# A change to a kernel

A Trainium2 kernel in Tile. Each change is traced through the code before it is run; then its result is given, and at the end why.

## The inputs

From the reference program:

~~~python
D_MODEL = 1024
BATCH = 1
SEQ = 256
DEPTH = 2
N_HEADS = 8
N_KV_HEADS = 2
HEAD_DIM = 64
ATTN_WIDTH = N_HEADS * HEAD_DIM
KV_WIDTH = N_KV_HEADS * HEAD_DIM
WINDOW = 128
ROT_DIM = HEAD_DIM // 4
ROPE_THETA = 500000.0
HGRN_HEADS = 4
HGRN_HEAD_DIM = 128
HGRN_WIDTH = HGRN_HEADS * HGRN_HEAD_DIM
CHUNK = 64
NORM_EPS = 1e-6
MASK_VALUE = -1e30
SPLITS = (ATTN_WIDTH, KV_WIDTH, KV_WIDTH, ATTN_WIDTH,
          HGRN_WIDTH, HGRN_WIDTH, HGRN_WIDTH, HGRN_WIDTH,
          D_MODEL, D_MODEL)
IN_WIDTH = 2 * ATTN_WIDTH + 2 * KV_WIDTH + 4 * HGRN_WIDTH + 2 * D_MODEL
DEPTH_2 = 1
N_ATT_HEADS = 8
ATT_WIDTH = N_ATT_HEADS * HEAD_DIM
Q_BLOCK = 128
CONV_WIDTH = 512
CONV_K = 3
N_GROUPS = 4
EXPERTS_PER_GROUP = 4
N_EXPERTS = N_GROUPS * EXPERTS_PER_GROUP
TOP_K_IN_GROUP = 2
D_EXPERT = 256
PLE_DIM = 256
EPS = 1e-6
NEG_INF = -1e30
PROJ_SIZES = (ATT_WIDTH, ATT_WIDTH, ATT_WIDTH, N_ATT_HEADS,
              CONV_WIDTH, CONV_WIDTH, CONV_WIDTH, D_MODEL, D_MODEL)
def setup_inputs(seed=0):
    out = dict(first_inputs(seed))
    for name, value in second_inputs(seed + 1).items():
        if name != "x":
            out[name + "_2"] = value
    return out
def setup_inputs(seed=0):
    import zlib
    import numpy as np
    out = dict(_drawn_inputs(seed))
    spreads = {}
    factors = {'attn_sinks': 8.0,
     'lb_logits': 6.515,
     'q_norm_g_2': 3.968,
     'k_norm_g_2': 4.785,
     'b_rg_2': 3.176,
     'b_re_2': 21.435,
     'ple_norm_g_2': 6.364}
    for name, (base, spread) in spreads.items():
        noise = np.random.default_rng([zlib.crc32(name.encode()), seed]).standard_normal(out[name].shape)
        drawn = base * np.exp(spread * noise) if base else spread * noise
        out[name] = __import__('jax').numpy.asarray(drawn.astype(out[name].dtype))
    for name, factor in factors.items():
        out[name] = (out[name] * factor).astype(out[name].dtype)
    return out
~~~

## The kernel

This version passes the check below. Parts that the changes do not touch are left out, as marked.

~~~python
from contextlib import ExitStack, contextmanager
from collections import deque
import numpy as np
import concourse.bass as bass
import concourse.tile as tile
from concourse import mybir
F32 = mybir.dt.float32
F32R = mybir.dt.float32r
I32 = mybir.dt.int32
AF = mybir.ActivationFunctionType
OP = mybir.AluOpType
AX = mybir.AxisListType
PSUM = bass.MemoryType.PSUM
SEQ = 256
DM = 1024
KT = DM // 128
EPS = 1e-6
NEG = -1e30
LEVELS = (1, 2, 4, 8, 16, 32)
NL = len(LEVELS)
NG, EG = 4, 4
NE = NG * EG
NP = NE // 2
CAP = 64
ENGINES = (mybir.EngineType.PE, mybir.EngineType.DVE, mybir.EngineType.Activation, mybir.EngineType.Pool, mybir.EngineType.SP)
# ... lines 26 to 28 left out
    cols, at = [], {}
    def put(name, arr):
        arr = np.asarray(arr, np.float32).reshape(128, -1)
        at[name] = (sum(c.shape[1] for c in cols), arr.shape[1])
        cols.append(arr)
# ... lines 34 to 49 left out
    def __init__(self):
        self.parts, self.units, self.off = [], [], 0
    def add(self, tag, arr):
        arr = np.ascontiguousarray(arr).reshape(128, -1)
        self.units.append((tag, self.off, arr.shape[1]))
        self.parts.append(arr.reshape(-1))
        self.off += arr.size
    def rows(self, tag, m):
        k, n = m.shape
        per = min(2048 // n, k // 128)
        m = m.reshape(k // (128 * per), per, 128, n).transpose(0, 2, 1, 3)
        for u in m:
            self.add(tag, u)
    def cols(self, tag, m):
        k, n = m.shape
        w = 1024 // (k // 128)
        m = m.reshape(k // 128, 128, n // (2 * w), 2, w).transpose(2, 1, 3, 0, 4)
        for u in m:
            self.add(tag, u)
# ... lines 69 to 116 left out
def ahead(g, n):
    tc = g.tc
    tc.cur_priority -= n
    g.off += n
    yield
    g.off -= n
    tc.cur_priority += n
def build(tc, h, units, at, n_keep, out):
    nc = tc.nc
    es = ExitStack()
    with es:
        g = Ctx()
        g.nc, g.tc, g.h, g.at = nc, tc, h, at
        g.off = 0
        g.wp = es.enter_context(tc.tile_pool(name="weights", bufs=1))
        g.keep = es.enter_context(tc.tile_pool(name="keep", bufs=1))
        g.acc = es.enter_context(tc.tile_pool(name="acc", bufs=4, space=PSUM))
        g.sm = es.enter_context(tc.tile_pool(name="sm", bufs=4, space=PSUM))
        g.units = units
        g.mid = es.enter_context(tc.tile_pool(name="mid", bufs=1))
        g.nt4 = 27
        start(g, n_keep)
        with tc.tile_pool(name="first", bufs=1) as pool:
            g.p = pool
            last = second_mix(g, *first_block(g))
        with tc.tile_pool(name="moe", bufs=1, reuse_waits="tile") as pool:
            g.p = pool
            ple_out(g, out, moe(g, last))
def bcast(ap, n=128):
    return bass.AP(tensor=ap.tensor, offset=ap.offset, ap=[[0, n]] + [list(x) for x in ap.ap])
class Stream:
    RAW = 3
# ... lines 149 to 155 left out
        self.bufs, self.slack = 9, 0
        self.behind = ()
# ... lines 158 to 166 left out
    def give(self, *kinds):
        g = self.g
        self.room.extend(kinds)
        while self.room and (self.order or self.early):
# ... lines 171 to 179 left out
            else:
                if kind == "t8":
                    t = t8(g, "wx8", F32, (128, 2048))
                else:
                    t = g.wp.tile([128, 2080], F32, tag="raw", name="raw", bufs=3)
# ... lines 185 to 189 left out
    def queue(self, out, src):
        with self.g.tc.issue_after(self.issued.ins) if self.issued is not None else ExitStack():
            self.issued = self.g.nc.sync.dma_start(out=out, in_=src)
    def plain(self, tag, n):
        i = self.used
        assert self.g.units[i][0] == tag
        self.used += 1
        return [x.rearrange("p (k c) -> p k c", c=n) for x in self.pieces.pop(i)]
    def refill(self):
        done = [i for i in sorted(self.kinds) if i < self.used]
        self.give(*(k for k in map(self.kinds.pop, done) if k != "t8"))
        if self.loaded >= self.plain1:
# ... lines 202 to 208 left out
            if self.behind:
                self.prepare(2 * self.plain1 + min(self.spare["t4"], 2 * self.spare["raw"], self.cap))
    def after(self, *ins):
        self.behind = [i.ins for i in ins]
    def load(self, upto):
        g = self.g
        while self.loaded < min(upto, len(g.units) if self.used > self.plain0 else self.plain0):
            tag, off, w = g.units[self.loaded]
            t = g.wp.tile([128, 2080], F32, tag="raw", name="raw", bufs=3)
# ... lines 218 to 226 left out
    def prepare(self, upto):
        g = self.g
        while self.split < min(upto, self.limit, self.low + self.bufs):
# ... lines 230 to 236 left out
            with ahead(g, -10), ExitStack() as es:
                for ins in self.behind:
                    es.enter_context(g.tc.issue_after(ins))
                a = g.nc.scalar.copy(hi[:, :w], raw)
                b = g.nc.vector.tensor_sub(lo[:, :w], raw, hi[:, :w].bitcast(F32))
# ... lines 242 to 246 left out
    def pump(self):
        if self.split < self.low + self.bufs - self.slack:
            self.prepare(self.split + 1)
    def take(self, tag, n):
        i = self.taken
        assert self.g.units[i // 2][0] == tag, (tag, self.g.units[i // 2])
        self.taken += 1
        self.prepare(i + 1)
        hi, lo, w = self.half[i]
        v = lambda t: t[:, :w].rearrange("p (k c) -> p k c", c=n)
        return i, v(hi), v(lo)
    def free(self, i):
        self.done.add(i)
        del self.half[i]
        while self.low in self.done:
            self.low += 1
WAIT = object()
class Lazy:
    def __init__(self, make):
        self.make, self.tile = make, None
    def __call__(self):
        if self.tile is None:
            self.tile = self.make()
        return self.tile
class Act:
    def __init__(self, hi, lo, have=()):
        self.hi, self.lo, self.have = hi, lo, set(have)
class Filler:
    def __init__(self, g):
        self.g = g
        self.q = deque()
    def add(self, gen):
        self.q.append(gen)
        return gen
    def fill(self, n):
        with ahead(self.g, -self.g.off):
            return self.fill_now(n)
    def fill_now(self, n):
        done = 0
        while done < n and self.q:
            try:
                if next(self.q[0]) is WAIT:
                    break
                done += 1
                self.g.st.pump()
            except StopIteration:
                self.q.popleft()
        return done
    def until(self, gen):
        while gen in self.q:
            before = len(self.q)
            assert self.fill(1) or len(self.q) < before
    def all(self):
        self.fill(1 << 30)
        assert not self.q
def mm3(g, out, wl, wr, first, last):
    nc = g.nc
    (ah, al), (bh, bl) = wl, wr
    nc.tensor.matmul(out, ah, bh, start=first, stop=False)
    nc.tensor.matmul(out, ah, bl, start=False, stop=False)
    nc.tensor.matmul(out, al, bh, start=False, stop=last)
def rows_job(g, specs, act, n, nk=KT, per=None, tile_first=False):
# ... lines 309 to 311 left out
    def part(t, ps, j, hi, lo):
        s = slice(t * 128, (t + 1) * 128)
        for k in range(per):
            kk = j * per + k
            mm3(g, ps[:, :n], (hT[:, kk, s], lT[:, kk, s]), (hi[:, k], lo[:, k]), kk == 0, kk == nk - 1)
    if tile_first:
        held = {}
        for t in range(2):
            for tag, evac in specs:
                ps = g.acc.tile([128, 512], F32, tag="acc", name="acc")
                for j in range(nh):
                    while t not in act.have:
                        yield WAIT
                    if t == 0:
# ... lines 326 to 330 left out
                    if j == nh - 1:
                        with ahead(g, -10):
                            evac(t, ps)
                    yield
    else:
        for tag, evac in specs:
            while len(act.have) < 2:
                yield WAIT
            ps = [g.acc.tile([128, 512], F32, tag="acc", name="acc") for _ in range(2)]
            for jj in range(0, nh, 2):
                held = {}
                for t in range(2):
                    for j in range(jj, min(jj + 2, nh)):
# ... lines 344 to 349 left out
                        if j == nh - 1:
                            with ahead(g, -10):
                                evac(t, ps[t])
                        yield
def cols_job(g, tag, act, ncol, evac, nk=KT):
# ... lines 355 to 359 left out
    for c in range(ncol // 128):
        if c % 2 == 0:
            ps = g.acc.tile([128, 2, 256], F32, tag="acc", name="acc")
# ... lines 363 to 373 left out
        if c % 2:
            with ahead(g, -10):
                evac(c // 2, ps)
        yield
def start(g, n_keep):
# ... lines 379 to 381 left out
    g.x = [g.keep.tile([128, DM], F32, name=f"x{t}") for t in range(2)]
    g.const = g.keep.tile([128, n_keep], F32, name="const")
# ... lines 384 to 386 left out
    def c(name, n=0):
        o, k = g.at[name]
        return g.const[:, o:o + (n or k)]
    g.c = c
    g.half = g.keep.tile([128, 8], F32, name="half")
# ... lines 392 to 395 left out
def warm_up(g, n):
    ps = g.sm.tile([128, 512], F32, tag="s", name="warm")
    for i in range(n):
        g.nc.tensor.matmul(ps[:, 0:256], g.zero[:, 0:128], g.zero, start=True, stop=True)
def rsqrt_mean(g, out, ss, n, scale=1.0, eps=EPS):
    nc = g.nc
    nc.vector.tensor_scalar(out, ss, scale / n, eps * scale, op0=OP.mult, op1=OP.add)
    nc.gpsimd.tensor_tensor(out, out, g.half[:, :out.shape[-1]], op=OP.pow)
class MeanRoot:
    def __init__(self, g, x, scr, scale=1.0):
        self.g, self.x, self.scr, self.scale = g, x, scr, scale
        self.ss = g.p.tile([128, 2], F32, tag="ss", name="ss", bufs=2)
    def half(self, c):
        s = slice(c * 512, (c + 1) * 512)
        self.g.nc.scalar.activation(self.scr[:, s], self.x[:, s], AF.Square, accum_out=self.ss[:, c:c + 1])
    def end(self):
        g, ss = self.g, self.ss
        r = g.p.tile([128, 1], F32, tag="rs", name="rs", bufs=2)
        g.nc.vector.tensor_add(r, ss[:, 0:1], ss[:, 1:2])
        rsqrt_mean(g, r, r, DM, self.scale)
        return r
def norm_scale(g, x, wb, h, r, behind=None):
    nc = g.nc
    with g.tc.issue_after(behind.ins) if behind is not None else ExitStack():
        for c in range(2):
            s = slice(c * 512, (c + 1) * 512)
            nc.vector.scalar_tensor_tensor(h[:, s], x[:, s], r, wb[:, s], op0=OP.mult, op1=OP.mult)
def double_norm(g, x, wf, wb):
    nc = g.nc
    y, h = t4(g, "y", shape=(128, DM)), t4(g, "h", shape=(128, DM))
    m = MeanRoot(g, x, h)
    ss = g.p.tile([128, 2], F32, tag="ss2", name="ss2")
# ... lines 428 to 433 left out
    q = g.p.tile([128, 1], F32, tag="rs2", name="rs2")
    nc.vector.tensor_add(q, ss[:, 0:1], ss[:, 1:2])
    for _ in range(2):
# ... lines 437 to 439 left out
    for c in range(2):
        s = slice(c * 512, (c + 1) * 512)
        nc.vector.scalar_tensor_tensor(h[:, s], y[:, s], q, wb[:, s], op0=OP.mult, op1=OP.mult)
        nc.scalar.activation(x[:, s], y[:, s], AF.Copy, scale=r)
    return h
def split_to(g, hi, lo, src):
    return g.nc.scalar.copy(hi, src), g.nc.vector.tensor_sub(lo, src, hi.bitcast(F32))
def transpose_split(g, src, dst, t, b0, nb):
    nc = g.nc
    s = slice(t * 128, (t + 1) * 128)
    for b in range(b0, nb, 4):
        ps = g.sm.tile([128, 4, 128], F32, tag="s", name="tr")
        for k in range(4):
            nc.tensor.transpose(ps[:, k], src[:, (b + k) * 128:(b + k + 1) * 128], g.c("ident"))
        last = split_to(g, dst.hi[:, b:b + 4, s], dst.lo[:, b:b + 4, s], ps)
    if nb == dst.hi.shape[1]:
        dst.have.add(t)
    return last
def normed(g, wb, hT, before):
    fl = g.fl
    h = [None] * 2
    mr = [None] * 2
    def squares(t):
        h[t] = t4(g, "h", shape=(128, DM))
        mr[t] = MeanRoot(g, g.x[t], h[t])
        for c in range(2):
            mr[t].half(c)
    def rest(t, fill, behind=None):
        norm_scale(g, g.x[t], wb, h[t], mr[t].end(), behind)
        for b in (0, 4):
            if fill:
                fl.fill((4 if b else 6) if t else 3)
            last = transpose_split(g, h[t], hT, t, b, b + 4)
        return last
    if before is None:
        for t in range(2):
            squares(t)
# ... lines 477 to 488 left out
def load_row(g, tag, src, n=DM):
    t = g.p.tile([128, n], F32, tag=tag, name=tag, bufs=g.nwb if tag == "wb" else 1)
    g.nc.sync.dma_start(out=t, in_=bcast(src))
    return t
def first_setup(g):
    nc, h, p = g.nc, g.h, g.p
    n = g.at["ident"][1]
    nc.sync.dma_start(out=g.const[:, n:], in_=h["const"][:, n:g.const.shape[1]])
    o1 = g.at["masks"][0]
    e1 = o1 + g.at["masks"][1]
    g.masks = p.tile([128, NL, 128], F32, name="masks")
    nc.sync.dma_start(out=g.masks, in_=h["const"][:, o1:e1].rearrange("p (l t) -> p l t", t=128))
    g.hw = [load_row(g, f"hw{l}", h["hgrn_norm_w"][l], 128) for l in range(2)]
    g.sinks = [load_row(g, f"sinks{l}", h["attn_sinks"][l], 8) for l in range(2)]
def rope_tables(g):
    nc, h, k = g.nc, g.h, g.p
    pos = k.tile([128, 2], I32, name="pos")
    nc.sync.dma_start(out=pos, in_=h["positions"][0].rearrange("(t p) -> p t", p=128))
    freq = k.tile([128, 8], F32, name="freq")
# ... lines 508 to 510 left out
    posf = k.tile([128, 2], F32, name="posf")
    nc.vector.tensor_copy(posf, pos)
    ang = k.tile([128, 2, 2, 8], F32, name="ang")
    n = k.tile([128, 2, 8], F32, name="turns")
# ... lines 515 to 520 left out
    for c in (6.28125, 0.0019350051879882812, None):
        c = float(np.float32(rest)) if c is None else c
        nc.vector.scalar_tensor_tensor(si, n, -c, si, op0=OP.mult, op1=OP.add)
        rest -= c
# ... lines 525 to 531 left out
def t2(g, name, dt=F32, shape=(128, 512)):
    return g.p.tile(list(shape), dt, tag="t2", name=name, bufs=g.nt2)
def t4(g, name, dt=F32, shape=(128, 4, 256)):
    return g.mid.tile(list(shape), dt, tag="t4", name=name, bufs=g.nt4)
class Pair:
    def __init__(self, g, name, dt=F32):
        self.lazy = Lazy(lambda: t4(g, name, dt, (128, 2, 512)))
    def __getitem__(self, t):
        return self.lazy()[:, t]
def t8(g, name, dt=F32, shape=(128, 8, 256)):
    return g.mid.tile(list(shape), dt, tag="t8", name=name, bufs=4)
def silu2(g, out, x, scr):
    g.nc.scalar.activation(scr, x, AF.Tanh, scale=0.5)
    g.nc.vector.scalar_tensor_tensor(out, scr, 1.0, x, op0=OP.add, op1=OP.mult)
def first_block(g):
    nc, h, p, fl = g.nc, g.h, g.p, g.fl
    g.nt2, g.nwb = 4, 2
    wb = load_row(g, "wb", h["norm_w"][0])
    nc.sync.dma_start(out=g.x[1], in_=h["x"][0, 128:256, :])
    last = None
    for l in range(2):
        last = first_layer(g, l, wb, last)
        wb = load_row(g, "wb", h["norm_w"][1] if l == 0 else h["final_norm_w"])
    return last, wb
def lower_bound(g):
    nc, h, p = g.nc, g.h, g.p
    e = t2(g, "lbe", shape=(128, 4, 128))[0:4, 0:2]
    m = g.lbr = p.tile([4, 128], F32, name="lbr")
# ... lines 560 to 569 left out
def spread_bound(g):
    nc = g.nc
    both = Pair(g, "lb")
    ps = g.sm.tile([128, 4, 128], F32, tag="s", name="lbp")
    for a in range(4):
        nc.tensor.matmul(ps[:, a], g.c("ident")[0:4, a:a + 1].to_broadcast([4, 128]), g.lbr, start=True, stop=True)
    ps = ps.rearrange("p a d -> p (a d)")
    nc.scalar.copy(both[0], ps)
    nc.vector.tensor_scalar(both[1], ps, -1.0, 1.0, op0=OP.mult, op1=OP.add)
    return both[0], both[1]
def first_layer(g, l, wb, last):
# ... lines 581 to 586 left out
    def evac_f(t, ps):
        nc.scalar.activation(sg[t], ps, AF.Sigmoid)
        nc.scalar.activation(kin[t], ps, AF.Sigmoid, scale=-1.0)
        if l:
            nc.vector.tensor_mul(sg[t], sg[t], oml)
            nc.vector.tensor_add(sg[t], sg[t], lb)
            nc.vector.tensor_mul(kin[t], kin[t], oml)
    def evac_qh(c, ps):
        s = qh()[:, 2 * c:2 * c + 2]
        silu2(g, s, ps, s)
    def evac_i(t, ps):
        nc.scalar.copy(v[t], ps)
    qk, va = {}, {}
    def evac_q(t, ps):
        qk[t] = p.tile([128, 10, 64], F32, tag="qk", name="qk", bufs=2)
        o = qk[t][:, 0:8, :].rearrange("p (j g) d -> p g j d", g=2)
        nc.scalar.activation(o, ps.rearrange("p (g j d) -> p g j d", g=2, d=64), AF.Copy, scale=0.125)
    def evac_kv(t, ps):
        va[t] = p.tile([128, 128], F32, tag="va", name="va", bufs=2)
        nc.scalar.copy(qk[t][:, 8:10, :], ps[:, 0:128].rearrange("p (g d) -> p g d", g=2))
        nc.scalar.copy(va[t], ps[:, 128:256])
    def evac_g(t, ps):
        silu2(g, gs[t], ps, gs[t])
        nc.vector.scalar_tensor_tensor(
            gs[t].rearrange("p (a d) -> p a d", d=128), gs[t].rearrange("p (a d) -> p a d", d=128), 0.5,
            g.hw[l].unsqueeze(1).to_broadcast([128, 4, 128]), op0=OP.mult, op1=OP.mult)
    zT = Lazy(lambda: t4(g, "zT"))
    def evac_z(c, ps):
        s = zT()[:, 2 * c:2 * c + 2]
        silu2(g, s, ps, s)
    gate = {w: [Pair(g, "gate") for _ in range(2)] for w in "ab"}
    def evac_gate(which):
        def f(c, ps):
            s = gate[which][c // 2][c % 2].rearrange("p (c t) -> p c t", c=2)
            nc.scalar.activation(s, ps, AF.Tanh, scale=0.5)
        return f
    if l:
        jf = fl.add(rows_job(g, [("f", evac_f), ("i", evac_i)], hT, 512, tile_first=True))
    else:
        jf = fl.add(rows_job(g, [("f", evac_f), ("i", evac_i)], hT, 512))
    jqh = fl.add(cols_job(g, "qh", hT, 512, evac_qh))
# ... lines 628 to 634 left out
    fl.add(cols_job(g, "ga", hT, 1024, evac_gate("a")))
    end = normed(g, wb, hT, last)
    if l == 0:
        with g.tc.issue_after(end[0].ins), g.tc.issue_after(end[1].ins):
            rope_tables(g)
    fl.until(jf)
# ... lines 641 to 643 left out
    g.st.bufs, g.st.slack = 6, 1
    bT.hi, bT.lo = t4(g, "bTh", F32R), t4(g, "bTl", F32R)
    fl.until(jqh)
    with ahead(g, 20):
        hgrn(g, l, sg, kin, qh(), v, gs, bT, jg)
    fl.until(jkv)
    aT = attention(g, l, qk, va, zT, jz)
    g.st.bufs, g.st.slack = 8, 0
# ... lines 652 to 654 left out
def gate_of(gate, which, c):
    return gate[which][c // 2][c % 2].rearrange("p (c t) -> p c t", c=2)
def evac_b(g, gate):
    def f(c, ps):
        s = gate_of(gate, "b", c)
        g.nc.vector.scalar_tensor_tensor(s, s, 1.0, ps, op0=OP.add, op1=OP.mult)
    return f
def merge(g, aT, gate):
    nc, fl = g.nc, g.fl
    g.mT = Act(t8(g, "mTh", F32R), t8(g, "mTl", F32R))
    def evac_a(c, ps):
        s, m = gate_of(gate, "a", c), gate_of(gate, "b", c)
        nc.vector.scalar_tensor_tensor(s, s, 1.0, ps, op0=OP.add, op1=OP.mult)
        nc.vector.tensor_add(m, m, s)
        hi, lo = (x[:, 2 * c:2 * c + 2] for x in (g.mT.hi, g.mT.lo))
        nc.scalar.activation(hi, m, AF.Copy, scale=0.5)
        nc.vector.scalar_tensor_tensor(lo, m, 0.5, hi.bitcast(F32), op0=OP.mult, op1=OP.subtract)
    fl.add(cols_job(g, "upa", aT, 1024, evac_a, nk=4))
    fl.all()
def out_job(g, tag, order, held):
    nc = g.nc
    hT, lT = g.mT.hi, g.mT.lo
    for c, ts in order:
        ps = {t: g.acc.tile([128, 512], F32, tag="acc", name="acc") for t in ts}
        for j in range(4):
            for t in ts:
                if (c, j) not in held:
                    held[c, j] = [g.st.take(tag, 512), 0]
                i, hi, lo = held[c, j][0]
# ... lines 684 to 690 left out
                if j == 3:
                    c2 = slice(c * 512, (c + 1) * 512)
                    nc.vector.tensor_add(g.x[t][:, c2], g.x[t][:, c2], ps[t])
                yield
def project_out(g, tag, mixed=False):
    held = {}
    g.st.bufs, g.st.slack = 9, 0
    g.fl.all()
    if mixed:
        first, last = [(0, (0, 1)), (1, (0,))], [(1, (1,))]
    else:
        first, last = [(0, (0,)), (1, (0,))], [(0, (1,)), (1, (1,))]
    g.fl.add(out_job(g, tag, first, held))
    g.fl.all()
    return g.fl.add(out_job(g, tag, last, held))
def hgrn(g, l, f, kin, qh, v, gs, bT, jg):
    nc, p, fl = g.nc, g.p, g.fl
    FK, QA = t8(g, "FK"), t8(g, "QA")
    F, K, Q = FK[:, 0:4], FK[:, 4:8], QA[:, 0:4]
    A = QA[:, 4:8].rearrange("p j (t k) -> p (j t) k", t=2)
    for src, dst, name in ((f, F, "fTp"), (kin, K, "kTp")):
        for t in range(2):
            ps = g.sm.tile([128, 4, 128], F32, tag="s", name=name)
# ... lines 714 to 718 left out
    for t in range(2):
        ts = slice(t * 128, (t + 1) * 128)
        ps = g.sm.tile([128, 4, 128], F32, tag="s", name="sc")
# ... lines 722 to 724 left out
    halves = lambda ap, w: ap.rearrange("p a (n s b) -> p a n s b", s=2, b=w)
    cut = lambda ap: ap[:, :, :, 0] if ap.shape[-1] == 1 else ap
    T = F
    t_all, at = t2(g, "T"), 0
    T2 = t2(g, "T2", shape=(128, 4, 128))
    for i, w in enumerate(LEVELS):
        ps = g.sm.tile([128, 8, 64], F32, tag="s", name="sc")
# ... lines 732 to 739 left out
        for x, s in ((k1, 1), (q2, 0)):
            d = tv[:, :, :, s]
            nc.vector.tensor_mul(x, x, d if w == 1 else d.unsqueeze(3).to_broadcast([128, 4, n, w]))
        if w == 1:
            new = T2
        else:
            new = t_all[:, at:at + 4 * n].rearrange("p (a n) -> p a n", a=4)
            at += 4 * n
        nc.vector.tensor_mul(new, tv[:, :, :, 0], tv[:, :, :, 1])
        T = new
        m = cut(halves(g.masks[:, i].unsqueeze(1), w)[:, :, :, 1]).bitcast(I32)
        out = cut(halves(A, w)[:, :, :, 1])
        data = ps if w == 1 else ps.rearrange("p a (n b) -> p a n b", b=w)
        nc.vector.copy_predicated(out, m.to_broadcast(list(out.shape)), data)
        fl.fill(2)
    ps = g.sm.tile([128, 8, 64], F32, tag="s", name="sc")
# ... lines 756 to 762 left out
    ps = g.sm.tile([128, 4, 128], F32, tag="s", name="kdp")
# ... lines 764 to 769 left out
    ps = g.sm.tile([128, 4, 128], F32, tag="s", name="U")
    for a in range(4):
        nc.tensor.matmul(ps[:, a], kd[:, a], vt[0][:, a], start=True, stop=True)
    S = t2(g, "S", shape=(128, 4, 128))
    nc.scalar.copy(S, ps)
    pso = []
    for t in range(2):
        ps = g.sm.tile([128, 4, 128], F32, tag="s", name="o")
# ... lines 778 to 785 left out
    for t in range(2):
        o = t2(g, "o", shape=(128, 4, 128))
        nc.scalar.activation(o, pso[t], AF.Square)
        r = p.tile([128, 4], F32, tag="or", name="or", bufs=2)
# ... lines 790 to 796 left out
def attention(g, l, qk, va, zT, jz):
    nc, p, fl = g.nc, g.p, g.fl
    qT = t4(g, "qT")
    kT = p.tile([128, 256], F32, tag="kTa", name="kTa")
    psk = g.sm.tile([128, 256], F32, tag="s", name="kTp")
    for t in range(2):
# ... lines 803 to 812 left out
        ps = g.sm.tile([128, 4, 128], F32, tag="s", name="qTp")
# ... lines 814 to 821 left out
    for t in range(2):
        nk = t + 1
        ts = slice(t * 128, (t + 1) * 128)
        def dots(ps, j, gg):
            gs = slice(gg * 64, (gg + 1) * 64)
            nc.tensor.matmul(ps, qT[gs, j, ts], kT[gs, :nk * 128], start=True, stop=True)
        def add_mask(out, ps, nh, hs):
            mask = g.c("neg_band") if t else g.c("neg_band")[:, 128:256]
            nc.vector.tensor_add(out, ps, mask.unsqueeze(1).to_broadcast([128, nh, nk * 128]))
        pm.append(logits(g, nk, dots, add_mask, sink))
        if t == 0:
            fl.fill(1)
    for t in range(2):
        nk = t + 1
        ts = slice(t * 128, (t + 1) * 128)
        PT = probabilities(g, ((2, 2, 2), (1, 1, 1))[t], nk, *pm[t], sink)
        ps = g.sm.tile([128, 4, 128], F32, tag="s", name="aTp")
# ... lines 839 to 848 left out
def logits(g, nk, dots, add_mask, sink=None):
    nc, p = g.nc, g.p
    n = nk * 128
    P = t8(g, "P", shape=(128, 8, n)) if nk > 1 else t4(g, "P", shape=(128, 8, n))
    m = p.tile([128, 3, 8], F32, tag="m", name="m", bufs=2)
    nh = 4 // nk
    for j0 in range(0, 4, nh):
        ps = [g.sm.tile([128, nh, n], F32, tag="s", name="S") for _ in range(2)]
# ... lines 857 to 859 left out
        for half in range(2):
            hs = slice(4 * half + j0, 4 * half + j0 + nh)
            add_mask(P[:, hs], ps[half], nh, hs)
            nc.vector.tensor_reduce(m[:, 0, hs], P[:, hs], op=OP.max, axis=AX.X)
    if sink is not None:
        nc.vector.tensor_max(m[:, 0], m[:, 0], sink)
        nc.vector.tensor_sub(m[:, 1], sink, m[:, 0])
    nc.vector.tensor_scalar(m[:, 0], m[:, 0], -1.0, None, op0=OP.mult)
    if sink is not None:
        nc.scalar.activation(m[:, 1], m[:, 1], AF.Exp)
    return P, m
def probabilities(g, steps, nk, P, m, sink=None):
# ... lines 872 to 875 left out
    PT = []
    for half in range(2):
        hs = slice(4 * half, 4 * half + 4)
        if sink is not None:
            nc.vector.tensor_add(m[:, 2, hs], m[:, 1, hs], m[:, 2, hs])
        nc.vector.reciprocal(m[:, 1, hs], m[:, 2, hs])
# ... lines 882 to 885 left out
        for b in range(nk):
            ps = g.sm.tile([128, 4, 128], F32, tag="s", name="PTp")
# ... lines 888 to 892 left out
def second_mix(g, last, wf):
    nc, h, p, fl = g.nc, g.h, g.p, g.fl
    wb = load_row(g, "wb", h["attn_norm_g_2"][0])
    bf = load_row(g, "bf", h["b_f_2"][0], 8)
    gq = p.tile([128, 2], F32, name="gq")
# ... lines 898 to 900 left out
    cw = p.tile([128, 12], F32, name="cw")
# ... lines 902 to 905 left out
    lf = p.tile([128, 2, 8], F32, name="lf")
    tmp8 = p.tile([128, 2, 2, 8], F32, name="tmp8")
    def evac_norm(store, scale):
        def f(t, ps):
            pv = ps.rearrange("p (h d) -> p h d", d=64)
            s = store[t].rearrange("p (h d) -> p h d", d=64)
            r = p.tile([128, 8], F32, tag="r8", name="r8", bufs=2)
            nc.scalar.activation(s, pv, AF.Square)
            nc.vector.tensor_reduce(r, s, op=OP.add, axis=AX.X)
            rsqrt_mean(g, r, r, 64, scale)
            nc.vector.tensor_mul(s, pv, r.unsqueeze(2).to_broadcast([128, 8, 64]))
        return f
    def evac_v(c):
        def f(t, ps):
            if c == 0:
                nc.scalar.copy(v[t][:, 0:260], ps[:, 0:260])
                return
            nc.scalar.copy(v[t][:, 260:512], ps[:, 0:252])
            a, b = tmp8[:, t, 0], tmp8[:, t, 1]
            nc.vector.tensor_add(a, ps[:, 252:260], bf)
            nc.vector.scalar_tensor_tensor(b, a, -1.0, a, op0=OP.mult, op1=OP.max)
            nc.scalar.activation(b, b, AF.Exp, scale=-1.0)
            nc.vector.tensor_scalar(b, b, 1.0, None, op0=OP.add)
            nc.scalar.activation(b, b, AF.Ln)
            nc.vector.scalar_tensor_tensor(lf[:, t], a, 0.0, b, op0=OP.min, op1=OP.subtract)
# ... lines 931 to 933 left out
    def evac_cc(c, ps):
        nc.scalar.copy(cc_()[:, 2 * c:2 * c + 2], ps)
    def evac_cu(c, ps):
        cc, y = cc_(), y_()
        if c == 0:
            u_.append(t4(g, "u", shape=(128, 4, 258)))
            nc.vector.memset(u_[0][:, :, 0:2], 0.0)
        u = u_[0]
        nc.vector.tensor_mul(u[:, 2 * c:2 * c + 2, 2:258], cc[:, 2 * c:2 * c + 2], ps)
        for k in range(2 * c, 2 * c + 2):
            nc.vector.tensor_scalar(y[:, k], u[:, k, 0:256], cw[:, k:k + 1], None, op0=OP.mult)
            for j in (1, 2):
                nc.vector.scalar_tensor_tensor(y[:, k], u[:, k, j:j + 256], cw[:, 4 * j + k:4 * j + k + 1],
                                               y[:, k], op0=OP.mult, op1=OP.add)
    def evac_cb(c, ps):
        s, y = slice(2 * c, 2 * c + 2), y_()
        if c == 0:
            cT.hi, cT.lo = t4(g, "cTh", F32R), t4(g, "cTl", F32R)
        nc.vector.tensor_mul(y[:, s], y[:, s], ps)
        split_to(g, cT.hi[:, s], cT.lo[:, s], y[:, s])
    gate = {w: [Pair(g, "gate") for _ in range(2)] for w in "ab"}
    def evac_gate(which):
        def f(c, ps):
            s = gate[which][c // 2][c % 2].rearrange("p (c t) -> p c t", c=2)
            nc.scalar.activation(s, ps, AF.Tanh, scale=0.5)
        return f
# ... lines 960 to 967 left out
    for t in range(2):
        if t:
            fl.until(last)
        hh = double_norm(g, g.x[t], wf, wb)
        for b in (0, 4):
            fl.fill(5 if t and not b else 4)
            transpose_split(g, hh, hT, t, b, b + 4)
    fl.until(jv)
    g.st.bufs, g.st.slack = 6, 1
    qT, kT = t4(g, "qT2"), t4(g, "kT2")
    L = [t4(g, "L", shape=(128, 2, 4, 128)) for _ in range(2)]
# ... lines 979 to 984 left out
    for t in range(2):
        ts = slice(t * 128, (t + 1) * 128)
        for src, dst in ((qn[t], qT), (kn[t], kT)):
            ps = g.sm.tile([128, 4, 128], F32, tag="s", name="qT2p")
            for j in range(4):
                nc.tensor.transpose(ps[:, j], src[:, j * 128:(j + 1) * 128], g.c("ident"))
            if dst is qT:
                nc.scalar.activation(dst[:, :, ts], ps, AF.Copy, scale=gq[:, 0:1])
            else:
                nc.scalar.copy(dst[:, :, ts], ps)
        fl.fill(1 + t)
    yT = Act(t4(g, "yTh", F32R), t4(g, "yTl", F32R), (0, 1))
    B = t8(g, "B", shape=(128, 2, 8, 128))
    X = [t4(g, "X", shape=(128, 8, 128)), B[:, 1]]
    band = g.c("neg_band")[:, 128:256].unsqueeze(1).to_broadcast([128, 4, 128])
    for t in range(2):
        for half in range(2):
            hs = slice(4 * half, 4 * half + 4)
            ps = g.sm.tile([128, 4, 128], F32, tag="s", name="cum")
# ... lines 1004 to 1008 left out
    for t in range(2):
        nk = t + 1
        ts = slice(t * 128, (t + 1) * 128)
        def dots(ps, j, hg):
            hs = slice(hg * 64, hg * 64 + 64)
            nc.tensor.matmul(ps, qT[hs, j, ts], kT[hs, j, :nk * 128], start=True, stop=True)
        def add_mask(out, ps, nh, hs):
            if t:
                bias = B[:, :, hs].rearrange("p b h s -> p h b s")
                out, ps = (x.rearrange("p h (b s) -> p h b s", b=2) for x in (out, ps))
            else:
                bias = X[0][:, hs]
            nc.vector.tensor_add(out, ps, bias)
# ... lines 1022 to 1024 left out
    for t in range(2):
        nk = t + 1
        ts = slice(t * 128, (t + 1) * 128)
        PT = probabilities(g, ((4, 3, 3), (2, 3, 1))[t], nk, *pm[t])
        ps = g.sm.tile([128, 4, 128], F32, tag="s", name="yTp")
# ... lines 1030 to 1036 left out
    g.st.bufs, g.st.slack = 8, 0
# ... lines 1038 to 1040 left out
def moe(g, last):
    nc, h, p, fl, tc = g.nc, g.h, g.p, g.fl, g.tc
    g.nwb = 1
    wb = load_row(g, "wb", h["ffn_norm_g_2"][0])
    wr = p.tile([128, KT, 20], F32, name="wr")
    nc.sync.dma_start(out=wr, in_=h["w_route"].rearrange("p (k c) -> p k c", c=20))
    br = p.tile([128, 20], F32, name="br")
    nc.sync.dma_start(out=br[:, 0:4], in_=bcast(h["b_rg_2"][0]))
    nc.sync.dma_start(out=br[:, 4:20], in_=bcast(h["b_re_2"][0]))
    pt = p.tile([128, 2, 256], F32, tag="sig", name="pt", bufs=3)
    nc.sync.dma_start(out=pt, in_=h["p_2"][0, 0].rearrange("(t p) d -> p t d", p=128))
    pT = [p.tile([128, 2, 256], F32R, tag="sig", name=n, bufs=3) for n in ("pTh", "pTl")]
    ps = g.sm.tile([128, 2, 256], F32, tag="s", name="pTp")
# ... lines 1054 to 1058 left out
    def ple_job():
        held = [g.st.take("ple", 1024) for _ in range(2)]
        for t in range(2):
            ple.append(t4(g, f"ple{t}", shape=(128, DM)))
            s = slice(t * 128, (t + 1) * 128)
            for c in range(2):
                cs = slice(c * 512, (c + 1) * 512)
                ps = g.acc.tile([128, 512], F32, tag="acc", name="acc")
# ... lines 1067 to 1070 left out
        for i, _, _ in held:
            g.st.free(i)
    def small(name, shape, dt=F32):
        return p.tile([128] + list(shape), dt, name=name)
    g.st.bufs, g.st.slack = 10, 0
    prio = g.c("prio")
    hh, hl, xw, rs, D = [], [], [], [], []
    h2T = t8(g, "h2T")
    psr = g.sm.tile([128, 2, 20], F32, tag="s", name="psr")
    psp = g.sm.tile([128, 3, NE], F32, tag="s", name="psp")
# ... lines 1081 to 1084 left out
    for t in range(2):
        xw.append(t4(g, f"xw{t}", shape=(128, DM)))
        hh.append(t4(g, f"hh{t}", F32R, (128, DM)))
        hl.append(t4(g, f"hl{t}", F32R, (128, DM)))
        D.append(t4(g, f"D{t}", F32R, (128, NE, CAP)))
    flat = lambda a: a.rearrange("p g e -> p (g e)")
    def route(t, b):
        c = slice(b * 512, (b + 1) * 512)
        ts = slice(t * 128, (t + 1) * 128)
        nc.vector.tensor_mul(xw[t][:, c], g.x[t][:, c], wb[:, c])
        ps = g.sm.tile([128, 4, 128], F32, tag="s", name="tr")
        for k in range(4):
            nc.tensor.transpose(ps[:, k], xw[t][:, (4 * b + k) * 128:(4 * b + k + 1) * 128], g.c("ident"))
        ins = nc.scalar.copy(h2T[:, 4 * b:4 * b + 4, ts], ps)
        for k in range(4 * b, 4 * b + 4):
            nc.tensor.matmul(psr[:, t], h2T[:, k, ts], wr[:, k], start=False, stop=(k == KT - 1), skip_group_check=True)
        return ins
    def choose(t):
        nc.vector.scalar_tensor_tensor(lg[:, t], psr[:, t], rs[t], br, op0=OP.mult, op1=OP.add)
# ... lines 1104 to 1121 left out
        if t == 0:
            nc.tensor.matmul(psp[:, 0], g.c("ustrict"), flat(sel[:, 0]), start=True, stop=True)
            nc.tensor.matmul(psp[:, 1], g.c("ones"), flat(sel[:, 0]), start=True, stop=False)
        else:
            nc.tensor.matmul(psp[:, 1], g.c("ustrict"), flat(sel[:, 1]), start=False, stop=True)
        nc.vector.scalar_tensor_tensor(place[:, t], psp[:, t], 1.0, flat(sel[:, t]), op0=OP.add, op1=OP.mult)
        for i in range(2):
            e = slice(8 * i, 8 * i + 8)
            c = slice(512 * i, 512 * i + 512)
            with tc.issue_after(chosen.ins):
                lo = nc.vector.scalar_tensor_tensor(hl[t][:, c], xw[t][:, c], rs[t], hh[t][:, c].bitcast(F32),
                                                    op0=OP.mult, op1=OP.subtract)
            with tc.issue_after(lo.ins):
                chosen = nc.vector.tensor_tensor(D[t][:, e], place[:, t, e].unsqueeze(2).to_broadcast([128, 8, CAP]),
                                                 g.c("iota").unsqueeze(1).to_broadcast([128, 8, CAP]), op=OP.is_equal)
# ... lines 1137 to 1155 left out
    def begin(t, b):
        if b == 0:
            mr.append(MeanRoot(g, g.x[t], hh[t]))
        mr[t].half(b)
        return route(t, b)
    def end(t, moved):
        rs.append(mr[t].end())
        with tc.issue_after(moved.ins):
            for c in range(2):
                c2 = slice(c * 512, c * 512 + 512)
                nc.scalar.activation(hh[t][:, c2], xw[t][:, c2], AF.Copy, scale=rs[t])
        choose(t)
        combine(t)
    with ahead(g, -20):
        begin(0, 0)
        begin(1, 0)
# ... lines 1172 to 1188 left out
    slots = [d.rearrange("p e s -> p (e s)") for d in D]
    held = {}
    def gather(i, k, t, j):
        ks = slice(k * 128, (k + 1) * 128)
        if t == 0 and j == 0:
            held[k] = g.acc.tile([128, 512], F32, tag="acc", name="acc")
        nc.tensor.matmul(held[k], (hh, hl)[j][t][:, ks], slots[t][:, i * 512:(i + 1) * 512],
                         start=(t == 0 and j == 0), stop=(t == 1 and j == 1))
        if t and j:
            copy = nc.vector.tensor_copy if k % 2 else nc.scalar.copy
            copy(hs[i][k // 4][:, k % 4], held[k])
    cs = small("cs", (NP,))
    DT = small("DT", (NP, 256), F32R)
    def turn_slots(t, b):
        ps = g.sm.tile([128, 4, 128], F32, tag="s", name="DTp")
        for q in range(4):
            o = (4 * b + q) * 128
            nc.tensor.transpose(ps[:, q], slots[t][:, o:o + 128].bitcast(F32), g.c("ident"))
        nc.scalar.copy(DT[:, 4 * b:4 * b + 4, t * 128:(t + 1) * 128], ps)
# ... lines 1208 to 1210 left out
    for k in range(4, KT):
        for t, j in ((0, 0), (0, 1), (1, 0), (1, 1)):
            gather(0, k, t, j)
        turn_slots(k // 2 - 2, k % 2)
    acc, hid, y = [], {}, {}
    def gate_up(q, j):
        if j == 0:
            hid[q] = g.sm.tile([128, 512], F32, tag="s", name="au")
        w = [g.st.plain("gu", 512) for _ in range(2)]
        for k in range(4):
            kk = 4 * j + k
            for i in range(2):
                half, o = divmod(2 * q + i, 8)
                nc.tensor.matmul(hid[q][64 * i:64 * i + 64], hs[half][kk // 4][:, kk % 4, o * 64:(o + 1) * 64],
                                 w[i][k // 2][:, k % 2], start=(kk == 0), stop=(kk == KT - 1), skip_group_check=True)
        if q:
            g.st.refill()
    def product(q):
        ps = hid[q]
        a = p.tile([128, 256], F32, tag="hid", name="hid", bufs=2)
        nc.scalar.activation(a, ps[:, 0:256], AF.Silu)
        nc.vector.scalar_tensor_tensor(a, a, cs[:, q:q + 1], ps[:, 256:512], op0=OP.mult, op1=OP.mult)
        hid[q] = a
    def turn(q):
        ps = g.sm.tile([128, 2, 128], F32, tag="s", name="hTp")
        for k in range(2):
            nc.tensor.transpose(ps[:, k], hid[q][:, k * 128:(k + 1) * 128], g.c("ident"))
        hid[q] = p.tile([128, 2, 128], F32, tag="hidT", name="hidT", bufs=2)
        nc.scalar.copy(hid[q], ps)
    def down(q):
# ... lines 1241 to 1243 left out
        for c in range(2):
            c2 = slice(c * 512, (c + 1) * 512)
            ps = g.sm.tile([128, 512], F32, tag="s", name="y")
            for k in range(2):
                for i in range(2):
                    nc.tensor.matmul(ps[64 * i:64 * i + 64], hT[:, k, 64 * i:64 * i + 64], w[i][k][:, 0, c2],
                                     start=(k == 0), stop=(k == 1), skip_group_check=True)
            last = split_to(g, y[q][0][:, c2], y[q][1][:, c2], ps)
        if q > NP - 4:
            g.st.after(*last)
            g.st.cap = (0, 3, 3)[q - NP + 3]
        g.st.refill()
    def scatter(q, t, cs=(0, 1)):
        if not acc:
            acc.extend([g.acc.tile([128, 512], F32, tag="acc", name="acc") for _ in range(2)] for _ in range(2))
        ts = slice(t * 128, (t + 1) * 128)
        for c in cs:
            c2 = slice(c * 512, (c + 1) * 512)
            for i in range(2):
                nc.tensor.matmul(acc[t][c], DT[:, q, ts], y[q][i][:, c2],
                                 start=(q == 0 and i == 0), stop=(q == NP - 1 and i == 1))
    def finish(t, c):
        if t:
            scatter(NP - 2, t, (c,))
        scatter(NP - 1, t, (c,))
        c2 = slice(c * 512, (c + 1) * 512)
        nc.vector.tensor_add(g.x[t][:, c2], g.x[t][:, c2], acc[t][c])
    tc.mark_branch_hint_location("past", "LikelyTaken", engines=list(ENGINES))
    gate_up(0, 0)
    psc = g.sm.tile([128, NP, 4], F32, tag="s", name="psc")
    for k in range(KT):
        for t, j in ((0, 0), (0, 1), (1, 0), (1, 1)):
            gather(1, k, t, j)
# ... lines 1277 to 1283 left out
    gate_up(0, 1)
    overflow(g, cnti, wb, rs, place, comb)
    g.st.refill()
    g.st.give("t4")
    product(0)
    g.wb = load_row(g, "wb", h["ple_norm_g_2"][0])
    for q in range(NP):
        if q + 1 < NP:
# ... lines 1292 to 1296 left out
        if q:
            for t in range(2 if q < NP - 1 else 1):
                scatter(q - 1, t)
        down(q)
    return finish
def overflow(g, cnti, wb, rs, place, comb):
    nc, h, p, tc = g.nc, g.h, g.p, g.tc
# ... lines 1304 to 1306 left out
    with tc.If(n > CAP, label="past"):
        hT = [t4(g, "ohT") for _ in range(2)]
        cw = []
        for t in range(2):
            ts = slice(t * 128, (t + 1) * 128)
            xw = t4(g, "oxw", shape=(128, DM))
            nc.vector.tensor_mul(xw, g.x[t], wb)
            for b in range(2):
                ps = g.sm.tile([128, 4, 128], F32, tag="s", name="otr")
                for k in range(4):
                    nc.tensor.transpose(ps[:, k], xw[:, (4 * b + k) * 128:(4 * b + k + 1) * 128], g.c("ident"))
                nc.scalar.copy(hT[b][:, :, ts], ps)
            w = p.tile([128, NE], F32, tag="ocw", name="ocw", bufs=2)
            nc.vector.scalar_tensor_tensor(w, place[:, t], CAP + 0.5, comb[:, t].rearrange("p g e -> p (g e)"),
                                           op0=OP.is_gt, op1=OP.mult)
            nc.vector.tensor_scalar(w, w, rs[t], None, op0=OP.mult)
            cw.append(w)
        def weights(u, s):
            _, off, w = g.units[u]
            raw = p.tile([128, 512], F32, tag="sig", name="oraw", bufs=3)
            src = h["w_all"][off:off + 128 * w].rearrange("(p c) -> p c", p=128)
            nc.sync.dma_start(out=raw, in_=src[:, s * 512:(s + 1) * 512])
            return raw
        for e in range(NE):
            q, i = divmod(e, 2)
            au = [g.sm.tile([128, 512], F32, tag="s", name="oau") for _ in range(2)]
            for k in range(KT):
                w = weights(first[4 * q + 2 * (k // 4) + i], k % 4)
                for t in range(2):
                    nc.tensor.matmul(au[t], hT[k // 4][:, k % 4, t * 128:(t + 1) * 128], w, start=(k == 0), stop=(k == KT - 1))
            aT = []
            both = p.tile([128, 2, 256], F32, tag="sig", name="oa", bufs=3)
            for t in range(2):
                a = both[:, t]
                nc.scalar.activation(a, au[t][:, 0:256], AF.Silu, scale=rs[t])
                nc.vector.scalar_tensor_tensor(a, a, cw[t][:, e:e + 1], au[t][:, 256:512], op0=OP.mult, op1=OP.mult)
                ps = g.sm.tile([128, 2, 128], F32, tag="s", name="oaTp")
                for k in range(2):
                    nc.tensor.transpose(ps[:, k], a[:, k * 128:(k + 1) * 128], g.c("ident"))
                aT.append(p.tile([128, 2, 128], F32, tag="hidT", name="oaT", bufs=2))
                nc.scalar.copy(aT[t], ps)
            for c in range(2):
                c2 = slice(c * 512, (c + 1) * 512)
                ps = [g.sm.tile([128, 512], F32, tag="s", name="oy") for _ in range(2)]
                for k in range(2):
                    w = weights(second[e], 2 * k + c)
                    for t in range(2):
                        nc.tensor.matmul(ps[t], aT[t][:, k], w, start=(k == 0), stop=(k == 1))
                for t in range(2):
                    nc.vector.tensor_add(g.x[t][:, c2], g.x[t][:, c2], ps[t])
def ple_out(g, out, finish):
    nc, h, p = g.nc, g.h, g.p
    hT = t8(g, "h3h", F32R), t8(g, "h3l", F32R)
    rs, held = [], {}
    for t in range(2):
        ts = slice(t * 128, (t + 1) * 128)
        xw = t4(g, "xw3", shape=(128, DM))
        with ahead(g, 100):
            for b in range(2):
                c = slice(b * 512, (b + 1) * 512)
                finish(t, b)
                nc.vector.tensor_mul(xw[:, c], g.x[t][:, c], g.wb[:, c])
                ps = g.sm.tile([128, 4, 128], F32, tag="s", name="tr")
                for k in range(4):
                    nc.tensor.transpose(ps[:, k], xw[:, (4 * b + k) * 128:(4 * b + k + 1) * 128], g.c("ident"))
                last = split_to(g, hT[0][:, 4 * b:4 * b + 4, ts], hT[1][:, 4 * b:4 * b + 4, ts], ps)
            g.st.after(*last)
            g.st.cap = 8
            mr = MeanRoot(g, g.x[t], xw, 4.0)
            for c in range(2):
                mr.half(c)
            rs.append(mr.end())
        for c in range(2):
            n = 256 if t and c else 512
            ps = [g.acc.tile([128, 512], F32, tag="acc", name="acc") for _ in range(512 // n)]
            for j in range(4):
                if t == 0:
                    held[c, j] = g.st.take("pg", 512)
            for q in range(512 // n):
# ... lines 1386 to 1392 left out
                s = p.tile([128, 512], F32, tag="sig", name="sig", bufs=3)
                c2 = slice(c * 512 + q * n, c * 512 + (q + 1) * n)
                nc.scalar.activation(s[:, :n], ps[q][:, :n], AF.Tanh, scale=rs[t])
                nc.vector.scalar_tensor_tensor(s[:, :n], s[:, :n], 1.0, g.ple[t][:, c2], op0=OP.add, op1=OP.mult)
                nc.vector.tensor_add(s[:, :n], s[:, :n], g.x[t][:, c2])
                nc.sync.dma_start(out=out[0, t * 128:(t + 1) * 128, c2], in_=s[:, :n])
_WEIGHTS = ["w_in", "w_up_attn", "w_up_hgrn", "w_out", "w_in_2", "w_out_att_2", "w_out_conv_2", "w_o_2",
            "w_gate_2", "w_up_2", "w_down_2", "w_pg_2", "w_ple_2"]
_SMALL = ["x", "positions", "norm_w", "attn_sinks", "hgrn_norm_w", "lb_logits", "final_norm_w", "p_2",
          "attn_norm_g_2", "b_f_2", "q_norm_g_2", "k_norm_g_2", "ffn_norm_g_2", "b_rg_2", "b_re_2", "ple_norm_g_2"]
def host_arrays(inputs):
    inputs = {k: np.asarray(v) for k, v in inputs.items()}
    ws = lay_out(**{n: inputs[n] for n in _WEIGHTS})
    const, at, n_keep = constants()
    arrays = {n: np.ascontiguousarray(inputs[n]) for n in _SMALL}
    arrays["w_all"] = np.concatenate(ws.parts)
    arrays["const"] = const
    arrays["conv_w"] = np.ascontiguousarray(
        inputs["conv_w_2"][0].reshape(3, 4, 128).transpose(2, 0, 1).reshape(128, 12))
    route = np.concatenate([inputs["w_rg_2"][0], inputs["w_re_2"][0]], 1)
    arrays["w_route"] = np.ascontiguousarray(route.reshape(KT, 128, 20).transpose(1, 0, 2).reshape(128, KT * 20))
    return arrays, ws.units, at, n_keep
def kernel(**inputs):
    import concourse.bacc as bacc
    from concourse.bass_utils import run_bass_kernel_spmd
    arrays, units, at, n_keep = host_arrays(inputs)
    nc = bacc.Bacc("TRN2", target_bir_lowering=False, num_devices=1)
    h = {n: nc.dram_tensor(f"in_{n}_dram", a.shape, mybir.dt.from_np(a.dtype), kind="ExternalInput").ap()
         for n, a in arrays.items()}
    out = nc.dram_tensor("out_0_dram", (1, SEQ, DM), F32, kind="ExternalOutput").ap()
    with tile.TileContext(nc) as tc:
        build(tc, h, units, at, n_keep, out)
    r = run_bass_kernel_spmd(nc, [{f"in_{n}_dram": a for n, a in arrays.items()}], core_ids=[0])
    return r.results[0]["out_0_dram"]
~~~

## The check

Each version is built for the chip and then run in the instruction-level simulator with its race detector on. The run must end, and the outputs must be finite and agree with the reference within bounds. A version can fail by a data race, a semaphore race, a deadlock, NaN or inf, wrong values, a read of memory that it has not written, or a refusal by the build. The simulator fills memory that was never written with NaN and refuses most reads of bytes that still belong to an earlier tile. Tile gives a tile its slot at its first write; tiles of one tag take their slots in the order in which the code first writes them, while other ready work may be reordered; a deadlock over slots is found when the kernel is built.

## Change 1, to the kernel above

~~~diff
--- before.py
+++ after.py
@@ -1262,12 +1262,13 @@
             for i in range(2):
                 nc.tensor.matmul(acc[t][c], DT[:, q, ts], y[q][i][:, c2],
                                  start=(q == 0 and i == 0), stop=(q == NP - 1 and i == 1))
-    def finish(t, c):
+    def finish(t, c, behind=None):
         if t:
             scatter(NP - 2, t, (c,))
         scatter(NP - 1, t, (c,))
         c2 = slice(c * 512, (c + 1) * 512)
-        nc.vector.tensor_add(g.x[t][:, c2], g.x[t][:, c2], acc[t][c])
+        with tc.issue_after(behind.ins) if behind is not None else ExitStack():
+            nc.vector.tensor_add(g.x[t][:, c2], g.x[t][:, c2], acc[t][c])
     tc.mark_branch_hint_location("past", "LikelyTaken", engines=list(ENGINES))
     gate_up(0, 0)
     psc = g.sm.tile([128, NP, 4], F32, tag="s", name="psc")
@@ -1312,7 +1313,7 @@
             xw = t4(g, "oxw", shape=(128, DM))
             nc.vector.tensor_mul(xw, g.x[t], wb)
             for b in range(2):
-                ps = g.sm.tile([128, 4, 128], F32, tag="s", name="otr")
+                ps = g.acc.tile([128, 4, 128], F32, tag="acc", name="otr")
                 for k in range(4):
                     nc.tensor.transpose(ps[:, k], xw[:, (4 * b + k) * 128:(4 * b + k + 1) * 128], g.c("ident"))
                 nc.scalar.copy(hT[b][:, :, ts], ps)
@@ -1329,7 +1330,7 @@
             return raw
         for e in range(NE):
             q, i = divmod(e, 2)
-            au = [g.sm.tile([128, 512], F32, tag="s", name="oau") for _ in range(2)]
+            au = [g.acc.tile([128, 512], F32, tag="acc", name="oau") for _ in range(2)]
             for k in range(KT):
                 w = weights(first[4 * q + 2 * (k // 4) + i], k % 4)
                 for t in range(2):
@@ -1340,14 +1341,14 @@
                 a = both[:, t]
                 nc.scalar.activation(a, au[t][:, 0:256], AF.Silu, scale=rs[t])
                 nc.vector.scalar_tensor_tensor(a, a, cw[t][:, e:e + 1], au[t][:, 256:512], op0=OP.mult, op1=OP.mult)
-                ps = g.sm.tile([128, 2, 128], F32, tag="s", name="oaTp")
+                ps = g.acc.tile([128, 2, 128], F32, tag="acc", name="oaTp")
                 for k in range(2):
                     nc.tensor.transpose(ps[:, k], a[:, k * 128:(k + 1) * 128], g.c("ident"))
                 aT.append(p.tile([128, 2, 128], F32, tag="hidT", name="oaT", bufs=2))
                 nc.scalar.copy(aT[t], ps)
             for c in range(2):
                 c2 = slice(c * 512, (c + 1) * 512)
-                ps = [g.sm.tile([128, 512], F32, tag="s", name="oy") for _ in range(2)]
+                ps = [g.acc.tile([128, 512], F32, tag="acc", name="oy") for _ in range(2)]
                 for k in range(2):
                     w = weights(second[e], 2 * k + c)
                     for t in range(2):
@@ -1362,10 +1363,11 @@
         ts = slice(t * 128, (t + 1) * 128)
         xw = t4(g, "xw3", shape=(128, DM))
         with ahead(g, 100):
+            mul = None
             for b in range(2):
                 c = slice(b * 512, (b + 1) * 512)
-                finish(t, b)
-                nc.vector.tensor_mul(xw[:, c], g.x[t][:, c], g.wb[:, c])
+                finish(t, b, mul)
+                mul = nc.vector.tensor_mul(xw[:, c], g.x[t][:, c], g.wb[:, c])
                 ps = g.sm.tile([128, 4, 128], F32, tag="s", name="tr")
                 for k in range(4):
                     nc.tensor.transpose(ps[:, k], xw[:, (4 * b + k) * 128:(4 * b + k + 1) * 128], g.c("ident"))
~~~

### Trace

**1. The diff, hunk by hunk.**
- `finish(t, c, behind=None)`: its DVE `tensor_add` into `g.x[t][:, c2]`, reading `acc[t][c]`, may be traced under `tc.issue_after(behind.ins)`.
- `otr`, `oau`, `oaTp` and `oy` in `overflow` move from pool `g.sm`, tag `"s"` (4 bufs), to `g.acc`, tag `"acc"` (4 bufs). Shapes are unchanged.
- `ple_out`: `mul = None` once per `t`; `finish(t, b, mul)`; the DVE `tensor_mul` into `xw` is kept in `mul`.

**2. Names and types in `finish`.** `tc` is bound in `moe` by `nc, h, p, fl, tc = ...`, and `finish` is a closure there. `ExitStack` is imported and serves as an empty context elsewhere. Is `mul.ins` valid? `lo = nc.vector.scalar_tensor_tensor(...)` followed by `tc.issue_after(lo.ins)` uses the same kind of handle. `mul` is assigned before its first non-None use. Closed.

**3. The new edge by hand.**
- t=0, b=0: `finish(0, 0, None)`, then mul(0,0) reads `x[0]` columns 0 to 511.
- t=0, b=1: add(0,1) is placed behind mul(0,0), then mul(0,1).
- t=1: `mul = None` again, so add(1,0) has no edge; add(1,1) goes behind mul(1,0).

Both ends are on DVE. The edge orders issue only, so does any data rely on it? mul(t,0) reads columns 0 to 511 and writes `xw` columns 0 to 511; add(t,1) touches columns 512 to 1023 and `acc[t][1]`. These are disjoint, so no data needs that order. The true dependencies, add(t,0) to mul(t,0) and `scatter` to add, still come from tile accesses.

**4. Can the edge close a cycle?** mul(t,0) needs add(t,0), `g.wb` and a `t4` slot for `xw3`. add(t,0) needs the c=0 scatters, which write `acc[t][0]`. None needs add(t,1), which the code writes after mul(t,0).

The slot deserves its own question: might `xw3` for t=1 wait for a `t4` tile that is freed only after add(1,1)? Readers of add(1,1)'s result are mul(1,1), `MeanRoot` and the final add for t=1. All follow through that same `xw3` and the transposed copy of it, so a slot freed only by them would already have blocked `xw3` without the edge. For t=0, the first pg accumulators may wait for `acc` slots freed by add(0,0) and add(0,1); by the new edge add(0,1) waits only for mul(0,0), which uses no `acc` tile. No cycle appears.

**5. Who holds `acc` when `overflow` begins?** `gather(1, k, t, j)` runs for k = 0..7, creating `held[k]` at t=0, j=0 and evacuating it at t=1, j=1 with `copy(hs[i][k // 4][:, k % 4], held[k])`. With 4 slots, k=4 takes a slot that an earlier tile has freed, and the last four tiles are k=4..7. Their copies are all written before `overflow`, so every holder has a release that does not depend on the block. The four scatter accumulators are made lazily by `if not acc:` in `scatter`, whose first printed call is `scatter(q - 1, t)` under `if q:` in the loop after `overflow`. They do not occupy the tag across the block. Part of that loop (1292 to 1296), `ple_job` and lines 1277 to 1283 are left out; nothing is assumed about them.

**6. Slot count inside the block.** `otr`: t=0, b=0 takes one slot; its four transposes are followed by `nc.scalar.copy(hT[b]...)`, which frees it. Four such tiles pass through.

Expert e=0: `oau` takes two slots, written alternately over k=0..7. Then `oaTp` for t=0 takes a third while au[1] is still live; its four-step path ends with `nc.scalar.copy(aT[t], ps)`. `oaTp` for t=1 takes the fourth, or one freed by au[0]. At c=0, `oy` takes two: au[0] and au[1] were last read by the activation and `scalar_tensor_tensor` for their t, before the `oaTp` transposes consumed `a`. At c=1 two more `oy` tiles follow, and the c=0 pair has been read by `tensor_add`. Expert e=7 repeats this with the earlier `oy` pair as the previous holders, and e=15 ends with its `oy` read by the adds.

Peak need is three live tiles for progress, four available. The rings `hidT` 2 and `sig` 3 keep their order. Order of first writes is the code order, and the ring likely advances without a circular wait.

**7. Legality and bank size.** `[128, 4, 128]` and `[128, 512]` F32 are 2048 bytes per partition, exactly one bank. `[128, 2, 128]` is 1024 bytes, padded to one bank. Both pools are PSUM, and the pool sizes do not grow: 4 + 4 banks. Readers are ACT and DVE, writers PE; no GpSimd operand is introduced. The `tensor_add` has one PSUM input, `ps[t]`.

**8. Stale accumulation.** Do reused banks carry bits or sums into new groups? Each `oau` and `oy` group starts with `start=(k == 0)` in its own bank, and scatter starts with `start=(q == 0 and i == 0)` for each `acc[t][c]`. The Trainium skill's PSUM page says the first matmul clears the whole bank's bits over the quadrants it writes; all these outputs span 128 partitions, and no two open groups share a bank. In `sm`, meanwhile, `hid[0]` stays open or full across the block undisturbed, with fewer neighbours than before.

**9. The path where the branch is not taken.** If n ≤ CAP, the matmuls inside the block never wait on the gather evacuations. Could `scatter(0, 0)` then overwrite a gather bank still being read? The gather copies run on DVE for odd k and ACT for even k. Scatter reads both halves of `y[0]`, written by `split_to`: an ACT copy and a DVE subtract, traced after those copies. The VectorE and ScalarE queues are strict FIFO by the Trainium skill's PSUM page, but that alone is start order. What closes the bank itself is the tile release: the tile's reader must be done before a later tile of the slot is written, and Tile generates those waits across `tc.If`. Its handling of the join is not printed here.

**10. The taken path at the join.** The last `oy` reads are `nc.vector.tensor_add(g.x[t][:, c2], ...)`. Scatter's tiles follow them in the tag, and `finish` later reads `g.x` with a tracked dependency. No value or rounding order changes: every matmul keeps its operands and flags.

**11. Weighing.** No step found a fault. The riskiest new access is the first scatter matmul into an `acc` bank also used under `tc.If`; `if not acc:` after `overflow` places its first write beyond the block, and tile releases guard it. The residual doubt is the scheduler's slot bookkeeping at the join. The forecast is that the version passes.

Verdict before the run: it passes the check (chance of passing: 89 in 100).

### Result

The version passed the check.

## Why change 1 passed

A near version deadlocked:

~~~text
DeadlockException: Deadlock detected!
Tile wb_7551 (needed by I-7552, InstDMACopy from kernel.py::491) is waiting for a slot of tag 'wb' (without tag= or offset=, a tile's tag is its name) of pool 'moe' (bufs=1); all of that tag's slots are held by wb_5857.
Tile otr_6335 (needed by I-6330, BassTileConditionalBlock from kernel.py::1310) is waiting for a slot of tag 's' of pool 'sm' (bufs=4); only 1 of that tag's slots is held (by au_6228), but this control-flow block can't start until as many are free as its body uses.
If the tiles on a line above must be live at the same time, raise bufs= for their tag or give some of them another tag.
[cut]
~~~

From that version to this one:

~~~diff
--- before.py
+++ after.py
@@ -1229,6 +1229,4 @@
         ps = hid[q]
         a = p.tile([128, 256], F32, tag="hid", name="hid", bufs=2)
-        if q == 0:
-            nc.vector.tensor_copy(a[:, 0:1], g.x[0][:, 0:1])
         nc.scalar.activation(a, ps[:, 0:256], AF.Silu)
         nc.vector.scalar_tensor_tensor(a, a, cs[:, q:q + 1], ps[:, 256:512], op0=OP.mult, op1=OP.mult)
@@ -1316,5 +1314,5 @@
             nc.vector.tensor_mul(xw, g.x[t], wb)
             for b in range(2):
-                ps = g.sm.tile([128, 4, 128], F32, tag="s", name="otr")
+                ps = g.acc.tile([128, 4, 128], F32, tag="acc", name="otr")
                 for k in range(4):
                     nc.tensor.transpose(ps[:, k], xw[:, (4 * b + k) * 128:(4 * b + k + 1) * 128], g.c("ident"))
@@ -1333,5 +1331,5 @@
         for e in range(NE):
             q, i = divmod(e, 2)
-            au = [g.sm.tile([128, 512], F32, tag="s", name="oau") for _ in range(2)]
+            au = [g.acc.tile([128, 512], F32, tag="acc", name="oau") for _ in range(2)]
             for k in range(KT):
                 w = weights(first[4 * q + 2 * (k // 4) + i], k % 4)
@@ -1344,5 +1342,5 @@
                 nc.scalar.activation(a, au[t][:, 0:256], AF.Silu, scale=rs[t])
                 nc.vector.scalar_tensor_tensor(a, a, cw[t][:, e:e + 1], au[t][:, 256:512], op0=OP.mult, op1=OP.mult)
-                ps = g.sm.tile([128, 2, 128], F32, tag="s", name="oaTp")
+                ps = g.acc.tile([128, 2, 128], F32, tag="acc", name="oaTp")
                 for k in range(2):
                     nc.tensor.transpose(ps[:, k], a[:, k * 128:(k + 1) * 128], g.c("ident"))
@@ -1351,5 +1349,5 @@
             for c in range(2):
                 c2 = slice(c * 512, (c + 1) * 512)
-                ps = [g.sm.tile([128, 512], F32, tag="s", name="oy") for _ in range(2)]
+                ps = [g.acc.tile([128, 512], F32, tag="acc", name="oy") for _ in range(2)]
                 for k in range(2):
                     w = weights(second[e], 2 * k + c)
~~~

The easiest place to break is the slots that `overflow` needs before it can start. The message gives the rule: the control-flow block waits until as many slots of a tag are free as its body uses.

In the near version the body draws on tag `s` (4 bufs), and `au_6228`, `hid[0]`, holds one slot. `product(0)` has to release it. There, `nc.vector.tensor_copy(a[:, 0:1], g.x[0][:, 0:1])` reads `g.x[0]`, which the block writes with `nc.vector.tensor_add(g.x[t][:, c2], g.x[t][:, c2], ps[t])`. The `activation` that reads `au` writes the same `a`, so it likely follows that copy. Block and `product(0)` then wait on each other. The wait for `wb` is likely a consequence: the block reads `wb_5857`.

This version drops the copy and moves the body's PSUM tiles to `acc`. There every gather bank is released by `copy(hs[i][k // 4][:, k % 4], held[k])`, which needs nothing from the block, and the scatter banks are made only under `if not acc:`, first called after `overflow` in the printed lines.

The kernel before the change used `s` in the block too; it was protected because `product(0)` read nothing that the block writes. Each difference alone: not run.

On a chip. No chip run of this version is shown, and a pass in the simulator leaves that open.

The trace in hindsight. The forecast was right. Step 5 decided it: the gather banks are released without the block, and scatter's come later.

Step 6 is false in "Peak need is three live tiles for progress, four available". By the message the block needs its whole share free before starting: with 1 of 4 `s` slots held, 3 were free and it could not start, so the body's share is 4. Step 5 supplies the four in `acc`.

The trace saw `hid[0]` in step 8 but did not ask whether it could keep the block from starting.

The result settles the doubts in steps 9 and 11 about the join only as far as the build and the path that the run took; which way the branch went is not shown. Step 5 left `ple_job` and other left-out lines open; the pass covers them.

To carry over. When tiles inside a `tc.If` body change pool tag, or work whose PSUM tile is held across the block gains a read of what the block writes, check that all the slots the body uses can come free without anything that waits on the block.
